# Rework of the kernel prologue: prompt loading by token chunk, input transposes in two token halves, and the PSUM banks and semaphores that serve them

A Trainium2 kernel in raw Bass, reviewed for correctness before it was run.

## The reference

~~~python
import jax, jax.numpy as jnp
from jax import lax
import numpy as np
D_MODEL = 1024
BATCH = 1
SEQ = 512
DEPTH = 2
DEC_BATCH = 8
DEC_SEQ = 4
PAST_LEN = 4096
PAGE_SIZE = 128
MIX_WIDTH = D_MODEL
H_GLA = 4
DV_GLA = (MIX_WIDTH // 2) // H_GLA
DK_GLA = DV_GLA // 2
GATE_RANK = 16
GATE_TEMP = 16.0
H_RET = 4
DK_RET = (MIX_WIDTH // 2) // H_RET
DV_RET = DK_RET
D_FF = ((8 * D_MODEL // 3 + 127) // 128) * 128
CHUNK = 64
ROPE_BASE = 10000.0
EPS = 1e-6
PROJ_SIZES = (H_GLA * DK_GLA, H_GLA * DK_GLA, H_GLA * DV_GLA, H_GLA * DV_GLA, GATE_RANK,
              H_RET * DK_RET, H_RET * DK_RET, H_RET * DV_RET, H_RET * DV_RET)
PROJ_COLS = sum(PROJ_SIZES)
kernel_name = "hymba_gla_retnet_macaron_step"
def rmsnorm(x, g):
    xf = x.astype(jnp.float32)
    y = xf * lax.rsqrt(jnp.mean(xf * xf, axis=-1, keepdims=True) + EPS)
    return (y * g.astype(jnp.float32)).astype(x.dtype)
def swiglu(x, w_gu, w_down):
    gate, up = jnp.split(x @ w_gu, 2, axis=-1)
    return (jax.nn.silu(gate) * up) @ w_down
def head_rmsnorm(o, g, dtype):
    B, T, H, dv = o.shape
    y = o * lax.rsqrt(jnp.mean(o * o, axis=-1, keepdims=True) + EPS)
    return (y.reshape(B, T, H * dv) * g.astype(jnp.float32)).astype(dtype)
def rotary(x, pos):
    half = x.shape[-1] // 2
    inv_freq = ROPE_BASE ** (-jnp.arange(half, dtype=jnp.float32) / half)
    ang = pos[:, None] * inv_freq[None, :]
    cos = jnp.cos(ang)[None, :, None, :]
    sin = jnp.sin(ang)[None, :, None, :]
    x1, x2 = x[..., :half], x[..., half:]
    return jnp.concatenate([x1 * cos - x2 * sin, x1 * sin + x2 * cos], axis=-1)
def to_chunks(x):
    B, T, H, d = x.shape
    n = -(-T // CHUNK)
    x = jnp.pad(x, ((0, 0), (0, n * CHUNK - T), (0, 0), (0, 0)))
    return x.reshape(B, n, CHUNK, H, d).transpose(1, 0, 3, 2, 4)
def from_chunks(o, T):
    n, B, H, C, d = o.shape
    return o.transpose(1, 0, 3, 2, 4).reshape(B, n * C, H, d)[:, :T]
def causal_mask():
    return jnp.tril(jnp.ones((CHUNK, CHUNK), dtype=bool))
def gla_chunk(S, inp):
    q, k, v, lg = inp
    b = jnp.cumsum(lg, axis=2)
    o_inter = jnp.einsum('bhtk,bhkv->bhtv', q * jnp.exp(b), S)
    diff = b[:, :, :, None, :] - b[:, :, None, :, :]
    decay = jnp.exp(jnp.where(causal_mask()[:, :, None], diff, -jnp.inf))
    A = jnp.einsum('bhtk,bhsk,bhtsk->bhts', q, k, decay)
    o = o_inter + jnp.einsum('bhts,bhsv->bhtv', A, v)
    b_last = b[:, :, -1:, :]
    S_new = jnp.exp(b_last[:, :, 0, :])[..., None] * S + jnp.einsum('bhsk,bhsv->bhkv', k * jnp.exp(b_last - b), v)
    return S_new, o
def ret_chunk(S, inp):
    q, k, v, lg = inp
    b = jnp.cumsum(lg[..., 0], axis=2)
    o_inter = jnp.exp(b)[..., None] * jnp.einsum('bhtk,bhkv->bhtv', q, S)
    D = jnp.exp(jnp.where(causal_mask(), b[:, :, :, None] - b[:, :, None, :], -jnp.inf))
    A = jnp.einsum('bhtk,bhsk->bhts', q, k) * D
    o = o_inter + jnp.einsum('bhts,bhsv->bhtv', A, v)
    b_last = b[:, :, -1:]
    S_new = jnp.exp(b_last[:, :, 0])[..., None, None] * S + jnp.einsum('bhsk,bhsv->bhkv', k * jnp.exp(b_last - b)[..., None], v)
    return S_new, o
def chunked_scan(step, S0, q, k, v, lg):
    T = q.shape[1]
    xs = tuple(to_chunks(a.astype(jnp.float32)) for a in (q, k, v, lg))
    S, o = lax.scan(step, S0.astype(jnp.float32), xs)
    return from_chunks(o, T), S
def mixer(h, pos, w_in, w_a2, b_a, gn_gla, gn_ret, w_out, s_gla, s_ret):
    B, T, _ = h.shape
    proj = h @ w_in
    offs, acc = [], 0
    for s in PROJ_SIZES[:-1]:
        acc += s
        offs.append(acc)
    q_a, k_a, v_a, g_a, a_lo, q_r, k_r, v_r, g_r = jnp.split(proj, offs, axis=-1)
    qa = q_a.reshape(B, T, H_GLA, DK_GLA) * (DK_GLA ** -0.5)
    ka = k_a.reshape(B, T, H_GLA, DK_GLA)
    va = v_a.reshape(B, T, H_GLA, DV_GLA)
    lg_a = jax.nn.log_sigmoid((a_lo @ w_a2 + b_a).astype(jnp.float32)).reshape(B, T, H_GLA, DK_GLA) / GATE_TEMP
    o_a, S_a = chunked_scan(gla_chunk, s_gla, qa, ka, va, lg_a)
    o_a = head_rmsnorm(o_a, gn_gla, h.dtype) * jax.nn.silu(g_a)
    qr = rotary(q_r.reshape(B, T, H_RET, DK_RET).astype(jnp.float32), pos)
    kr = rotary(k_r.reshape(B, T, H_RET, DK_RET).astype(jnp.float32), pos) * (DK_RET ** -0.5)
    vr = v_r.reshape(B, T, H_RET, DV_RET)
    log_gamma = jnp.log1p(-jnp.exp2(-5.0 - jnp.arange(H_RET, dtype=jnp.float32)))
    lg_r = jnp.broadcast_to(log_gamma[None, None, :, None], (B, T, H_RET, 1))
    o_r, S_r = chunked_scan(ret_chunk, s_ret, qr, kr, vr, lg_r)
    o_r = head_rmsnorm(o_r, gn_ret, h.dtype) * jax.nn.silu(g_r)
    out = jnp.concatenate([o_a, o_r], axis=-1) @ w_out
    return out, S_a.astype(s_gla.dtype), S_r.astype(s_ret.dtype)
def trunk(x, pos, s_gla, s_ret, norm_g, w1_gu, w1_down, w2_gu, w2_down,
          w_in, w_a2, b_a, gn_gla, gn_ret, w_out):
    new_gla, new_ret = [], []
    for l in range(DEPTH):
        n = norm_g[l]
        x = x + 0.5 * rmsnorm(swiglu(rmsnorm(x, n[0]), w1_gu[l], w1_down[l]), n[1])
        m, S_a, S_r = mixer(rmsnorm(x, n[2]), pos, w_in[l], w_a2[l], b_a[l], gn_gla[l], gn_ret[l], w_out[l],
                            s_gla[l], s_ret[l])
        x = x + rmsnorm(m, n[3])
        x = x + 0.5 * rmsnorm(swiglu(rmsnorm(x, n[4]), w2_gu[l], w2_down[l]), n[5])
        new_gla.append(S_a)
        new_ret.append(S_r)
    return x, jnp.stack(new_gla), jnp.stack(new_ret)
def setup_inputs(seed: int = 0) -> dict:
    key = jax.random.key(seed)
    ks = jax.random.split(key, 16)
    f = jnp.float32
    nrm = lambda k, shape, s: jax.random.normal(k, shape, f) * s
    return {
        "x_prompt": nrm(ks[0], (BATCH, SEQ, D_MODEL), 1.0),
        "x_sample": nrm(ks[1], (DEC_BATCH, DEC_SEQ, D_MODEL), 1.0),
        "state_gla": nrm(ks[2], (DEPTH, DEC_BATCH, H_GLA, DK_GLA, DV_GLA), 2.0),
        "state_ret": nrm(ks[3], (DEPTH, DEC_BATCH, H_RET, DK_RET, DV_RET), 2.0),
        "norm_g": 1.0 + nrm(ks[4], (DEPTH, 6, D_MODEL), 0.05),
        "w1_gu": nrm(ks[5], (DEPTH, D_MODEL, 2 * D_FF), D_MODEL ** -0.5),
        "w1_down": nrm(ks[6], (DEPTH, D_FF, D_MODEL), D_FF ** -0.5),
        "w2_gu": nrm(ks[7], (DEPTH, D_MODEL, 2 * D_FF), D_MODEL ** -0.5),
        "w2_down": nrm(ks[8], (DEPTH, D_FF, D_MODEL), D_FF ** -0.5),
        "w_in": nrm(ks[9], (DEPTH, D_MODEL, PROJ_COLS), D_MODEL ** -0.5),
        "w_a2": nrm(ks[10], (DEPTH, GATE_RANK, H_GLA * DK_GLA), GATE_RANK ** -0.5),
        "b_a": nrm(ks[11], (DEPTH, H_GLA * DK_GLA), 0.1),
        "gn_gla": 1.0 + nrm(ks[12], (DEPTH, H_GLA * DV_GLA), 0.05),
        "gn_ret": 1.0 + nrm(ks[13], (DEPTH, H_RET * DV_RET), 0.05),
        "w_out": nrm(ks[14], (DEPTH, MIX_WIDTH, D_MODEL), MIX_WIDTH ** -0.5),
    }
def reference(x_prompt, x_sample, state_gla, state_ret, norm_g, w1_gu, w1_down, w2_gu, w2_down,
              w_in, w_a2, b_a, gn_gla, gn_ret, w_out):
    params = (norm_g, w1_gu, w1_down, w2_gu, w2_down, w_in, w_a2, b_a, gn_gla, gn_ret, w_out)
    B, T, _ = x_prompt.shape
    zero_gla = jnp.zeros((DEPTH, B, H_GLA, DK_GLA, DV_GLA), x_prompt.dtype)
    zero_ret = jnp.zeros((DEPTH, B, H_RET, DK_RET, DV_RET), x_prompt.dtype)
    pos_p = jnp.arange(T, dtype=jnp.float32)
    y_prompt, gla_p, ret_p = trunk(x_prompt, pos_p, zero_gla, zero_ret, *params)
    Ts = x_sample.shape[1]
    pos_s = PAST_LEN + jnp.arange(Ts, dtype=jnp.float32)
    y_sample, gla_s, ret_s = trunk(x_sample, pos_s, state_gla, state_ret, *params)
    return (y_prompt, y_sample, gla_p, ret_p, gla_s, ret_s)
_drawn_inputs = setup_inputs
def setup_inputs(seed=0):
    import zlib
    import numpy as np
    out = dict(_drawn_inputs(seed))
    spreads = {}
    factors = {}
    for name, (base, spread) in spreads.items():
        noise = np.random.default_rng([zlib.crc32(name.encode()), seed]).standard_normal(out[name].shape)
        drawn = base * np.exp(spread * noise) if base else spread * noise
        out[name] = __import__('jax').numpy.asarray(drawn.astype(out[name].dtype))
    for name, factor in factors.items():
        out[name] = (out[name] * factor).astype(out[name].dtype)
    return out
~~~

## The kernel before

This version passed the check below.

Parts that the change does not touch are left out, as marked.

~~~python
from contextlib import ExitStack
import concourse.bass as bass
from concourse import mybir
F32 = mybir.dt.float32
F32R = mybir.dt.float32r
U8 = mybir.dt.uint8
ALU = mybir.AluOpType
ACT = mybir.ActivationFunctionType
AX = mybir.AxisListType
P = 128
EPS = 1e-6
LN_EXP = "natural_log_exp_and_others"
GATE_TEMP = 16.0
SPLIT_SLOTS = 4
UNITS = 4
UNIT_KT = 8
CH = 128
LEVELS = (64, 32, 16, 8, 4, 2, 1)
X_PARTS = 4
class Signal:
    def __init__(self, sem, per_layer):
        self.sem, self.per = sem, per_layer
    def at(self, l, i):
        return l * self.per + (i + 1)
def const_layout(HR, T, TS, NS):
    cols, at = {}, 0
    for name, n in (("ident", P), ("ones", P), ("eps", 1), ("cos", T), ("sin", T), ("decay_mask", HR * CH),
                    ("q_decay", HR * CH), ("k_decay", HR), ("k_decay_s", HR), ("decay_mask_s", HR * TS),
                    ("scan_keep", T), ("batch_mask", NS)):
        cols[name] = (at, at + n)
        at += n
    return cols, at
def trunk_kernel(nc, x_prompt, x_sample, state_gla, state_ret, norm_g, w1_gu, w1_down, w2_gu, w2_down,
                 w_in, w_a2, b_a, gn_gla, gn_ret, w_out, consts, masks,
                 y_prompt, y_sample, gla_p, ret_p, gla_s, ret_s, gammas):
    DEPTH, NS, HG, DKG, DV = state_gla.shape
    HR, DKR = state_ret.shape[2:4]
    TP, D = x_prompt.shape[1:]
    DS = x_sample.shape[1]
    TS = NS * DS
    T = TP + TS
    HALF = T // 2
    TA = 2 * CH
    TOK = (slice(0, TA), slice(TA, T))
    KD = D // P
    KP = KD // 2
    FF = w1_down.shape[1]
    KF = FF // P
    GR = w_a2.shape[1]
    NCH = TP // CH
    HA = HG + HR
    QT = HG * DKG // P
    NN = norm_g.shape[1]
    DOWN_KT = [(KF + UNITS - 1 - u) // UNITS for u in range(UNITS)]
    FULL_KT = [KD] * UNITS
    HELD_UNITS = (0, 1, 2)
    HELD = sum(DOWN_KT[u] for u in HELD_UNITS)
    cc, _ = const_layout(HR, T, TS, NS)
    V_GLA = DEPTH * NN * KD
    V_RET = V_GLA + DEPTH * HG
    V_BA = V_RET + DEPTH * HR
    NV = V_BA + DEPTH * QT
    GLA_V = 2 * HG * DKG
    GLA_G = GLA_V + HG * DV
    A_LO = GLA_G + HG * DV
    RET_Q = A_LO + GR
    RET_K = RET_Q + HR * DKR
    RET_V = RET_K + HR * DKR
    RET_G = RET_V + HR * DV
    IN_GROUPS = (("qk_a", 0), ("q_r", RET_Q), ("k_r", RET_K), ("v_a", GLA_V), ("v_r", RET_V),
                 ("g_a", GLA_G), ("g_r", RET_G))
    NIN = 1 + UNITS * len(IN_GROUPS)
    UP_GROUPS, DOWN_GROUPS, OUT_GROUPS = KF // 2, KD, KD // UNITS
    UP = (0, UP_GROUPS + DOWN_GROUPS + len(IN_GROUPS) + OUT_GROUPS)
    DOWN = (UP[0] + UP_GROUPS, UP[1] + UP_GROUPS)
    WIN = DOWN[0] + DOWN_GROUPS
    WOUT = WIN + len(IN_GROUPS)
    GROUPS = DOWN[1] + DOWN_GROUPS
    NL = len(LEVELS)
    SCAN_SLOT = 5
    STEPS = ["q", "k"] + list(range(NL))
    STEP_SLOTS = [6, 8, 10, 12, 14, 15, 16, 17, 18, 19]
    DIFF_SLOT = dict(zip(STEP_SLOTS, STEPS))
    PROD_SLOT = dict(zip(STEP_SLOTS[1:], STEPS))
    SCORE_SLOT = {t + 1: s for t, s in PROD_SLOT.items() if s not in ("q", "k")}
    SCORE_SLOT.update({21: NL, 22: NL + 1})
    TAKE_SLOT = {t + 1: n for t, n in SCORE_SLOT.items()}
    DIAG_SLOT = STEP_SLOTS[-1] + 1
    ROT0 = 1 + UNITS
    V_LAST = 5 * UNITS
    G0 = V_LAST + 1
    S = NCH
    QUADS = P // TS
    KR, KG = HR * P, QT * P
    IN_ORDER = (1, 2, 3, 0) + tuple(range(4, NIN))
    IN_BANK = [6, 0, 2, 4] + [2 * (t % 2) for t in range(4, NIN)]
    IN_SLOT_STEPS = {23: ("turn", 0), 24: ("scores", 0), 25: ("out", 0), 26: ("turn", 1)}
    HALF_STEPS = {"out": ("squares", "root"), "scores": ("scores", "state")}
    TURN_BANKS = (7, 4, 5)
    WARM_UP, AHEAD_OF_6 = 7, 4
    STATS_AT, SUMS_AT = (2, 2, 4), 3
    assert NCH == 4
    BANK0 = (4, 4, 0, 4, 0)
    BACK_BANKS = ((2, 3), (5, 7), (1, 3), (5, 7), (1, 3))
    BACK_S_AT = 6
    DELTAS_BEHIND = {1: (0, 1), 2: (2, 3), 3: (4,), 4: (5, 6), 5: (7,)}
    UPDATE_ORDER = tuple(range(HG, HA)) + tuple(range(HG))
    with ExitStack() as ctx:
        def sb(name, shape, dt=F32):
            return ctx.enter_context(nc.sbuf_tensor(name, shape, dt))
        def sem(name):
            return ctx.enter_context(nc.semaphore(name))
        def sig(name, per_layer):
            return Signal(sem(name), per_layer)
        def overlay(*tensors):
            out = []
            with ExitStack() as place:
                for name, shape, dt in tensors:
                    out.append(place.enter_context(nc.sbuf_tensor(name, shape, dt)))
# ... lines 120 to 129 left out
        tmp = sb("tmp", [P, 2, T])
        vecs = sb("vecs", [P, NV])
        chunk_decay = sb("chunk_decay", [P, QT, NCH + NS])
        s_gla = sb("s_gla", [P, 2, 2, QT, DV])
# ... lines 134 to 179 left out
        QW = NS * TS
# ... lines 181 to 184 left out
        ps = ctx.enter_context(nc.psum_tensor("ps", [P, 8, 512], F32))
        ps_row = ps.rearrange("p b c -> p (b c)")
        def pair(i):
            at = 2 * i * 512 + 512 - TA
            return ps_row[:, at:at + T]
        def bank_part(bank, a):
            return ps[:, bank, 512 - TA:512] if a == 0 else ps[:, bank + 1, 0:T - TA]
        ROOM = 512 - (T - TA)
        STATS_PLACE = ((slice(0, TA), ps[:, 0, 0:TA]), (slice(TA, TA + ROOM), ps[:, 1, T - TA:512]),
                       (slice(TA + ROOM, T), ps[:, 3, T - TA:T - TA + T - TA - ROOM]))
        def c(name, parts=P):
            a, b = cc[name]
            return cst[0:parts, a:b]
        ident, ones, eps = c("ident"), c("ones"), c("eps")
        cos, sin = c("cos"), c("sin")
        def gain(l, n, k):
            return vecs[:, bass.ds(l * (NN * KD) + (n * KD + k), 1)]
        def post_gain(l, q, k):
            return vecs[:, bass.ds(l * (NN * KD) + ((2 * q + 1) * KD + k), 1)]
        tables_spread = sem("tables_spread")
        tables_loaded, masks_loaded, x_loaded = sem("tables_loaded"), sem("masks_loaded"), [sem(f"x_loaded{i}") for i in range(X_PARTS)]
        loaded, vec_turned, vec_ready = sem("loaded"), sem("vec_turned"), sem("vec_ready")
        raw_ready = [sem(f"raw_ready{i}") for i in range(UNITS)]
        units_issued, mask_begun, sample_begun = sem("units_issued"), sem("mask_begun"), sem("sample_begun")
        hi_split = sem("hi_split")
        split_ready = [sem(f"split_ready{i}") for i in range(SPLIT_SLOTS)]
        split_used = [sem(f"split_used{i}") for i in range(SPLIT_SLOTS)]
        x_turned = sem("x_turned")
        s_zeroed = sem("s_zeroed")
        w_a2_loaded, a_loaded = sem("w_a2_loaded"), sem("a_loaded")
        a_high, a_split, a_done = sig("a_high", 1), sig("a_split", 1), sig("a_done", 1)
        xh_ready, xs_ready = sig("xh_ready", 3 * 2 * KD), sig("xs_ready", 3 * 2 * KD)
        xsq_ready, xsq_step, pre_sum = sig("xsq_ready", 3 * KP), sig("xsq_step", 3 * KP), sig("pre_sum", 3)
        out_part_done = sig("out_part_done", 4)
        part_done, held_used = sig("part_done", 2), sig("held_used", 2 * len(HELD_UNITS))
        pre_log, pre_ready = sig("pre_log", 3), sig("pre_ready", 3)
        Y_AT = (0, KD + 1, 2 * KD + 3)
        y_sq, y_read = sig("y_sq", 3 * KD + 4), sig("y_read", 3 * KD + 4)
        acc_step = sig("acc_step", 3 * (KD - 2))
        post_sum, post_log, post_ready = sig("post_sum", 3 * 2), sig("post_log", 3 * 2), sig("post_ready", 3 * 2)
        x_ready = sig("x_ready", 3 * 2 * KP)
        y_scaled = sig("y_scaled", 3 * 2 * KP)
        gate_scaled, up_scaled = sig("gate_scaled", 2 * KF), sig("up_scaled", 2 * KF)
        gate_silu, h_prod = sig("gate_silu", 2 * KF), sig("h_prod", 2 * KF)
# ... lines 229 to 237 left out
        NSTEP = NCH + 1
# ... lines 239 to 257 left out
        CONV = (slice(0, TA), slice(TA, TP), slice(TP, T))
        def head_gain(l, h):
            return vecs[:, bass.ds(l * HG + ((V_GLA if h < HG else V_RET - HG) + h), 1)]
        def wait(eng, signal, l, i):
            eng.wait_ge(signal.sem, signal.at(l, i))
        def split_slot(u, half):
            return 2 * (u % 2) + half
        def half_units(kt):
            return (0, 0, (kt + 1) // 2), (1, (kt + 1) // 2, kt // 2)
        UNIT_ORDER = tuple((u, half) for u in range(UNITS) for half in range(2))
        PAIR_ORDER = ((0, 0), (1, 0), (0, 1), (1, 1)) + UNIT_ORDER[4:]
        def wait_unit(eng, g, u):
            eng.wait_ge(split_used[split_slot(u, 1)], 2 * g + (u // 2 + 2))
        def wait_in_tile(eng, l, t):
            wait_unit(eng, l * GROUPS + (WIN + (t - 1) // UNITS), (t - 1) % UNITS)
        def y_buf(q):
            return y_out if q == 1 else y
        held_ends = [sum(DOWN_KT[:u + 1]) * 2 * P for u in HELD_UNITS]
        needs = [min(n for n, end in enumerate(held_ends) if end >= min((k + 1) * T, held_ends[-1])) for k in range(KD)]
        HELD_PLACE = {k: n for k, n in enumerate(needs) if k == 0 or n != needs[k - 1]}
        STATS_BEHIND = {(l, q): (l, q - 1) if q else (l - 1, 2) for l in range(DEPTH) for q in range(3) if l or q}
        def wait_x(eng, l, q, a, k):
            if l == 0 and q == 0:
                eng.wait_ge(x_ready.sem, k + 2)
            else:
                eng.wait_ge(x_ready.sem, X0 + (l * 3 + q - 1) * 2 * KP + a * KP + k // 2 + 1)
        THIRD_OWN, LAST_OWN = {2: w_third}, {2: w_third, 3: w_fourth}
        def weight_place(u, half, k0, n, keep, own=None):
            if own is not None:
                return own[:, k0:k0 + n, 0, :], own[:, k0:k0 + n, 1, :]
            if keep:
                at = sum(DOWN_KT[:u]) + k0
                return held[:, at:at + n, 0, :], held[:, at:at + n, 1, :]
            s = split_slot(u, half)
            return w_hi[:, s, 0:n, :], w_lo[:, s, 0:n, :]
        def ahead_of_wait(eng):
            eng.wait_ge(loaded, LOADS)
        YD = KD // 2
        W = YD * P
        X0 = KD + 1
        STATE_DMAS = (3 + QT + HR) * 16
        STATE_LOADS = (QT + HR) * 16
        LOADS = 6 * 16
        @block.sync
        def _(sp):
            sp.dma_start(cst[:, 0:cc["cos"][0]], consts[:, 0:cc["cos"][0]]).then_inc(loaded, 16)
            for i in range(X_PARTS):
                cols = slice(i * D // X_PARTS, (i + 1) * D // X_PARTS)
                sp.dma_start(x_tok[:, 0:NCH, cols], x_prompt[0, :, cols].rearrange("(c p) d -> p c d", p=P))\
                    .then_inc(x_loaded[i], 16)
            def unit(g, u, rows, kt):
                sp.wait_ge(split_ready[split_slot(u, 1)], 2 * g + (u // 2 + 1))
                sp.sem_inc(units_issued, 1)
                sp.dma_start(raw[:, u, 0:kt, :], rows.rearrange("(k p) m -> p k m", p=P)).then_inc(raw_ready[u], 16)
            def k_parts(g, w, l, cols, kts):
                k0 = 0
                for u in range(UNITS):
                    unit(g, u, w[l, k0 * P:(k0 + kts[u]) * P, cols], kts[u])
                    k0 += kts[u]
            def ffn(l, f, w_gu, w_down):
                with sp.Fori(0, UP_GROUPS) as i:
                    for u in range(UNITS):
                        unit(l * GROUPS + UP[f] + i, u, w_gu[l, :, bass.ds(i * (2 * P) + (u // 2 * P + u % 2 * FF), P)], KD)
                with sp.Fori(0, DOWN_GROUPS) as m:
                    k_parts(l * GROUPS + DOWN[f] + m, w_down, l, bass.ds(m * P, P), DOWN_KT)
            with sp.Fori(0, DEPTH) as l:
                ffn(l, 0, w1_gu, w1_down)
                for j, (_, col) in enumerate(IN_GROUPS):
                    for u in range(UNITS):
                        unit(l * GROUPS + (WIN + j), u, w_in[l, :, col + u * P:col + (u + 1) * P], KD)
                for j in range(OUT_GROUPS):
                    for u in range(UNITS):
                        unit(l * GROUPS + (WOUT + j), u, w_out[l, :, j * (UNITS * P) + u * P:j * (UNITS * P) + (u + 1) * P], KD)
                    if j == 0:
                        sp.wait_ge(in_read.sem, l * NIN + NIN)
                        for h in range(HR):
                            sp.dma_start(ret_state[:, h, :, :], state_ret[l, :, h].rearrange("b k v -> k b v"))\
                                .then_inc(states_loaded, 16)
                        for q in range(QT):
                            sp.dma_start(gla_state[:, q, :, :], state_gla[l, :, 2 * q:2 * q + 2]
                                         .rearrange("b p k v -> (p k) b v")).then_inc(states_loaded, 16)
                ffn(l, 1, w2_gu, w2_down)
            y_rows = y_prompt[0].rearrange("(c p) d -> p c d", p=P)
            sp.wait_ge(y_copied, 4)
            sp.dma_start(y_rows[:, 0:2, :], y_tok[:, 0:2, :]).then_inc(stored, 16)
            sp.wait_ge(y_copied, 6)
            sp.dma_start(y_rows[:, 2:4, 0:W], y_tok[:, 2:4, 0:W]).then_inc(stored, 16)
            sp.wait_ge(y_copied_dve, 2)
            sp.dma_start(y_rows[:, 2:4, W:2 * W], y_tok[:, 2:4, W:2 * W]).then_inc(stored, 16)
            sp.wait_ge(y_copied, 7)
            sp.wait_ge(y_copied_dve, 3)
            sp.dma_start(y_sample.rearrange("b t d -> (b t) d"), y_tok[0:TS, NCH, :]).then_inc(stored, 16)
            sp.wait_ge(stored, 4 * 16)
        @block.gpsimd
        def _(pool):
            for s in range(SPLIT_SLOTS):
                pool.sem_inc(split_ready[s], 2)
            pool.wait_ge(loaded, LOADS)
            def group(g, kts, order=UNIT_ORDER, keep=(), own={}):
                for i, (u, half) in enumerate(order):
# ... lines 358 to 368 left out
            def mask_queries(l):
                pool.wait_ge(tables_loaded, 16)
                wait(pool, o_ready, l, NCH - 2)
                pool.sem_inc(mask_begun, 1)
# ... lines 373 to 385 left out
            for l in range(DEPTH):
                for f in range(2):
# ... lines 388 to 393 left out
                    if f == 0:
# ... lines 395 to 401 left out
                        mask_queries(l)
                        group(l * GROUPS + WOUT, FULL_KT)
                        group(l * GROUPS + WOUT + 1, FULL_KT, own=LAST_OWN)
        @block.tensor
        def _(pe):
# ... lines 407 to 410 left out
            def products(wh, wl, hi, lo, kx, bank, start, stop, parts=(0, 1)):
                for n, (w, v) in enumerate(((wh, hi), (wh, lo), (wl, hi))):
                    for a in parts:
                        mm = pe.matmul(bank_part(bank, a), w, v[:, kx, TOK[a]], start=(start and n == 0),
                                       stop=(stop and n == 2))
                return mm
            def unit(g, u, kt, hi, lo, k0, bank, first, last, before_k=None, halves=(0, 1)):
                for half, h0, n in half_units(kt):
# ... lines 419 to 422 left out
                    for k in range(n):
                        if before_k:
                            before_k(k0 + h0 + k)
                        mm = products(w_hi[:, s, k, :], w_lo[:, s, k, :], hi, lo, k0 + h0 + k, bank, first and h0 + k == 0, last and h0 + k == kt - 1)
                    mm.then_inc(split_used[s], 1)
            def keep_clock_up(n, bank):
                for _ in range(n):
                    pe.matmul(ps[:, bank, 0:2 * P], ones, cst[:, 0:2 * P], start=True, stop=True)
            def pre_stats(l, q):
                wait(pe, xsq_step, l, q * KP + KP - 1)
                for cols, place in STATS_PLACE:
                    mm = pe.matmul(place, ones, x_sq[:, 0, cols], start=True, stop=True)
                mm.then_inc(pre_sum.sem, 1)
            def up_chunk(g, par):
                for j in range(2):
                    unit(g, 2 * par + j, KD, xs_hi, xs_lo, 0, 4 * par + 2 * j, True, True)
            def first_three(l, q, g0):
                for a in range(2):
                    for half, k0, n in half_units(KD):
                        if a == 0:
                            for j in range(2):
                                wait_split(g0, j, half)
                        for k in range(n):
                            if a == 0 and k0 + k == STATS_AT[q] and (l, q) in STATS_BEHIND:
                                post_stats(*STATS_BEHIND[l, q], 1)
                            wait(pe, xs_ready, l, (q * 2 + a) * KD + k0 + k)
                            for j in range(2):
                                s = split_slot(j, half)
                                mm = products(w_hi[:, s, k, :], w_lo[:, s, k, :], xs_hi, xs_lo, k0 + k, 2 * j,
                                              k0 + k == 0, k0 + k == KD - 1, parts=(a,))
                                if a == 1 and k == n - 1:
                                    mm.then_inc(split_used[s], 1)
                    for half, k0, n in half_units(KD):
# ... lines 456 to 458 left out
                            mm = products(w_third[:, k0 + k, 0, :], w_third[:, k0 + k, 1, :], xs_hi, xs_lo, k0 + k, 4,
                                          k0 + k == 0, k0 + k == KD - 1, parts=(a,))
                        if a == 1:
                            mm.then_inc(split_used[split_slot(2, half)], 1)
            def ffn(l, f):
                g0 = l * GROUPS + UP[f]
                if f == 1:
                    wait(pe, s_updated, l, HA - 1)
                elif l == 0:
                    keep_clock_up(WARM_UP, 6)
                first_three(l, 2 * f, g0)
                unit(g0, 3, KD, xs_hi, xs_lo, 0, 6, True, True,
                     before_k=lambda k: pre_stats(l, 2 * f) if k == SUMS_AT else None)
                with pe.Fori(1, UP_GROUPS) as i:
                    for par in range(2):
                        pe.wait_ge(up_scaled.sem, l * up_scaled.per + i * 2 + (f * KF + par - 1))
                        up_chunk(g0 + i, par)
                wait(pe, up_scaled, l, f * KF + KF - 2)
                def down_tile(m, par, before_k=None):
# ... lines 478 to 492 left out
            def last_down_tile(l, f):
                g = l * GROUPS + DOWN[f] + KD - 1
                starts = [sum(DOWN_KT[:u]) for u in range(UNITS)]
                for a, order in ((0, (0, 1, 2, 3)), (1, (3, 0, 1, 2))):
                    for u in order:
                        for half, h0, n in half_units(DOWN_KT[u]):
# ... lines 499 to 502 left out
                            for k in range(n):
                                kx = starts[u] + h0 + k
                                mm = products(wh[:, k, :], wl[:, k, :], h_hi, h_lo, kx, 2, u == order[0] and h0 + k == 0,
                                              u == order[-1] and h0 + k == DOWN_KT[u] - 1, parts=(a,))
                                if k == n - 1 and a == (0 if u in HELD_UNITS else 1):
# ... lines 508 to 772 left out
            def last_out_tiles(l):
# ... lines 774 to 793 left out
                part(3, 0, 0)
                part(3, 0, 1)
                part(3, 1, 0)
                wait(pe, y_read, l, Y_AT[1] + KD - 2)
                post_stats(l, 1, 0)
                part(3, 1, 1)
                part(2, 1, 0)
                part(2, 1, 1)
            pe.wait_ge(loaded, LOADS)
            pe.transpose(ps[:, 5, 0:NV], vec_rows[0:NV, :], ident[0:NV, 0:NV]).then_inc(vec_turned, 1)
            for d in range(KD):
                mm = pe.transpose(ps[:, 4, d * TS:(d + 1) * TS], x_tok[0:TS, NCH, d * P:(d + 1) * P], ident[0:TS, 0:TS])
            mm.then_inc(x_turned, 1)
            for d in range(KD):
                if d % (KD // X_PARTS) == 0:
                    pe.wait_ge(x_loaded[d // (KD // X_PARTS)], 16)
                if d == 2:
                    pe.wait_ge(vec_ready, 1)
                else:
                    pe.wait_ge(x_ready.sem, max(d - 1, 1))
                for c_ in range(NCH):
                    mm = pe.transpose(ps[:, TURN_BANKS[d % 3], c_ * P:(c_ + 1) * P], x_tok[:, c_, d * P:(d + 1) * P], ident)
                mm.then_inc(x_turned, 1)
            for l in range(DEPTH):
                ffn(l, 0)
                first_three(l, 1, l * GROUPS + WIN)
                gate_tile(l)
                for t in range(UNITS, NIN - 2):
                    in_tile(l, t)
                    if t == UNITS:
                        gate_logits(l)
                    if t in SCORE_SLOT:
# ... lines 826 to 843 left out
            for a in range(2):
# ... lines 845 to 848 left out
                for d in range(KD):
                    wait_x(pe, DEPTH, 0, a, d)
                    for c_ in range(2 * a, 2 * a + 2):
                        mm = pe.transpose(ps[:, 2 * c_ + d // YD, d % YD * P:(d % YD + 1) * P],
                                          x[:, d, c_ * P:(c_ + 1) * P], ident)
                    if d % YD == YD - 1:
                        mm.then_inc(y_turned, 1)
            pe.wait_ge(y_copied, 4)
            for d in range(KD):
                mm = pe.transpose(ps[0:TS, 2 * (d // YD), d % YD * P:(d % YD + 1) * P], x[:, d, TP:T], ident)
            mm.then_inc(y_turned, 1)
        @block.scalar
        def _(act):
# ... lines 862 to 871 left out
            def post_root(l, q, a):
                wait(act, post_sum, l, 2 * q + a)
                root(acc[:, TOK[a]], bank_part(4, a), 2 * q + a, post_log, post_ready, l)
            def split_high(g, u, kts, halves_of=(0, 1), keep=False, own=None):
                for half in halves_of:
                    if half == 0:
                        act.wait_ge(raw_ready[u], g * 16 + 16)
                    _, k0, n = half_units(kts[u])[half]
                    if not keep and own is None:
                        act.wait_ge(split_used[split_slot(u, half)], 2 * g + (u // 2 + 1))
                    hi, _ = weight_place(u, half, k0, n, keep, own)
                    act.activation(hi, raw[:, u, k0:k0 + n, :], ACT.Copy).then_inc(hi_split, 1)
            def split_in(l, t):
                if t < NIN:
                    split_high(l * GROUPS + (WIN + (t - 1) // UNITS), (t - 1) % UNITS, FULL_KT)
                else:
                    split_high(l * GROUPS + WOUT, t - NIN, FULL_KT)
            def first_group(l, q):
                return l * GROUPS + (UP[0], WIN, UP[1])[q]
            def pre_norm(l, q, first=0):
                g = first_group(l, q)
                for k in range(first, KD):
                    pre_high(l, q, 0, k)
                    if l == 0 and q == 0 and 1 <= k <= 4:
                        split_high(g, (k - 1) % 2, FULL_KT, ((k - 1) // 2,))
                if l == 0 and q == 0:
                    act.dma_start(cst[:, cc["cos"][0]:], consts[:, cc["cos"][0]:]).then_inc(tables_loaded, 16)
                    act.dma_start(mask_rows[:, :], masks).then_inc(masks_loaded, 16)
                if (l, q) in STATS_BEHIND:
                    post_root(*STATS_BEHIND[l, q], 1)
                if q != 2:
                    split_high(g, 2, FULL_KT, own=w_third)
                for k in range(KD):
                    pre_high(l, q, 1, k)
                    if k % 4 == 3:
                        pre_square(l, q, k // 2 - 1)
                        pre_square(l, q, k // 2)
                split_high(g, 3, FULL_KT)
                if q != 1:
                    split_high(g + 1, 0, FULL_KT)
                if q == 0:
                    act.dma_start(a_raw[:, :, :], w_in[l, :, A_LO:A_LO + GR].rearrange("(k p) m -> p k m", p=P))\
# ... lines 914 to 917 left out
                wait(act, pre_sum, l, q)
                for cols, place in STATS_PLACE:
                    o = act.activation(rstd_pre[:, cols], place, ACT.Ln, bias=eps, scale=1.0 / D)
                o.then_inc(pre_log.sem, 1)
                wait(act, pre_log, l, q)
                act.activation(rstd_pre[:, :], rstd_pre[:, :], ACT.Exp, scale=-0.5).then_inc(pre_ready.sem, 1)
            def up_pair(l, f, i, next_kts, units=((0, 1), (2, 3))):
                for par in range(2):
                    at = l * gate_scaled.per + i * 2 + (f * KF + par + 1)
                    act.wait_ge(gate_scaled.sem, at)
                    act.activation(tmp[:, 0, :], tmp[:, 0, :], ACT.Silu).then_inc(gate_silu.sem, 1)
                    act.wait_ge(h_prod.sem, at)
                    act.activation(h_hi[:, bass.ds(i * 2 + par, 1), :], tmp[:, 0:1, :], ACT.Copy).then_inc(hh_ready.sem, 1)
                    for u in units[par]:
                        split_high(l * GROUPS + UP[f] + i + 1, u, next_kts)
            def up(l, f):
                act.preload_act_table(ACT.Silu)
# ... lines 935 to 950 left out
            def split_behind(l, q, g0, m):
# ... lines 952 to 957 left out
                elif m + 2 < KD:
                    split_high(g0 + (m + 2) // UNITS, (m + 2) % UNITS, FULL_KT, (1,), own=w_fourth)
            def evict(l, q, m, cols=slice(0, T)):
                tile = pair((2 if q == 1 else 0) + m % 2)[:, cols]
                if m >= 2:
                    wait(act, acc_step, l, q * (KD - 2) + max(m - 2, 1) - 1)
                act.activation(sq[:, m % 2, cols], tile, ACT.Square).then_inc(y_sq.sem, 1)
                act.activation(y_buf(q)[:, m, cols], tile, ACT.Copy, scale=post_gain(l, q, m))\
                    .then_inc(y_read.sem, 1)
# ... lines 967 to 1082 left out
                if h >= HG:
                    wait(act, s_updated, l, i)
                    act.dma_start(ret_s[l, :, h - HG].rearrange("b k v -> k b v"), ret_state[:, h - HG, :, :])\
                        .then_inc(states_stored, 16)
                elif h % 2:
                    wait(act, s_updated, l, i)
                    act.dma_start(gla_s[l, :, h - 1:h + 1].rearrange("b p k v -> (p k) b v"),
                                  gla_state[:, h // 2, :, :]).then_inc(states_stored, 16)
            act.preload_act_table_set(LN_EXP)
            act.dma_start(x_tok[0:TS, NCH, :], x_sample.rearrange("b t d -> (b t) d")).then_inc(loaded, 16)
            for row, v in ((0, norm_g.rearrange("l n (k p) -> (l n k) p", p=P)),
                           (V_GLA, gn_gla.rearrange("l (k p) -> (l k) p", p=P)),
                           (V_RET, gn_ret.rearrange("l (k p) -> (l k) p", p=P)),
                           (V_BA, b_a.rearrange("l (k p) -> (l k) p", p=P))):
                act.dma_start(vec_rows[row:row + v.shape[0], :], v).then_inc(loaded, 16)
            act.wait_ge(vec_turned, 1)
            act.activation(vecs[:, :], ps[:, 5, 0:NV], ACT.Copy).then_inc(vec_ready, 1)
            act.wait_ge(vec_ready, 1)
            for l in range(DEPTH):
                for n in (1, 5):
                    g = vecs[:, (l * NN + n) * KD:(l * NN + n + 1) * KD]
                    act.activation(g, g, ACT.Copy, scale=0.5).then_inc(vec_ready, 1)
            for l in range(DEPTH):
                pre_norm(l, 0, 4 if l else 0)
                up(l, 0)
                post_norm(l, 0, l * GROUPS + DOWN[0], down_unit)
                pre_norm(l, 1, 4)
                for t in range(UNITS + 1, SCAN_SLOT + 2):
                    split_in(l, t)
                wait(act, z_ready, l, 0)
                for q in range(QT):
                    o = act.activation(e_buf[:, q, :], pair(2 + q), ACT.Abs,
# ... lines 1115 to 1177 left out
        def _(dve):
            def pre_low(l, q, a, k):
                wait(dve, xh_ready, l, (2 * q + a) * KD + k)
                dve.scalar_tensor_tensor(out=xs_lo[:, k, TOK[a]], in0=x[:, k, TOK[a]], scalar=gain(l, 2 * q, k),
                                         in1=xs_hi[:, k, TOK[a]].bitcast(F32), op0=ALU.mult, op1=ALU.subtract)\
                   .then_inc(xs_ready.sem, 1)
            def add_x_squares(l, q):
                for n, (to, frm, size, ready, step) in enumerate(((0, 2, 2, 1, None), (4, 6, 2, 3, None), (0, 4, 2, None, 1),
                                                                  (0, 1, 1, None, 2))):
                    if ready is not None:
                        wait(dve, xsq_ready, l, q * KP + ready)
                    if step is not None:
                        wait(dve, xsq_step, l, q * KP + step)
                    dve.tensor_tensor(x_sq[:, to:to + size, :], x_sq[:, to:to + size, :], x_sq[:, frm:frm + size, :], ALU.add)\
                       .then_inc(xsq_step.sem, 1)
            def up(l, f):
                with dve.Fori(0, UP_GROUPS) as i:
                    for par in range(2):
# ... lines 1196 to 1200 left out
                        dve.tensor_tensor(tmp[:, 1, :], pair(2 * par + 1), rstd_pre[:, :], ALU.mult)\
                           .then_inc(up_scaled.sem, 1)
                        dve.wait_ge(gate_silu.sem, at)
                        dve.wait_ge(up_scaled.sem, at)
                        dve.tensor_tensor(tmp[:, 0, :], tmp[:, 0, :], tmp[:, 1, :], ALU.mult).then_inc(h_prod.sem, 1)
                        dve.wait_ge(hh_ready.sem, at)
                        tile = bass.ds(i * 2 + par, 1)
                        dve.tensor_tensor(h_lo[:, tile, :], tmp[:, 0:1, :], h_hi[:, tile, :].bitcast(F32), ALU.subtract)\
                           .then_inc(h_ready.sem, 1)
                        dve.wait_ge(h_ready.sem, at)
            def add_squares(l, q, m):
                if m == 0 or m == KD - 1:
# ... lines 1213 to 1219 left out
            def residual(l, q, pre=None):
# ... lines 1221 to 1223 left out
                for a in range(2):
# ... lines 1225 to 1230 left out
                    def add_y(j):
                        wait(dve, y_scaled, l, (2 * q + a) * KP + j)
                        xj = x[:, 2 * j:2 * j + 2, TOK[a]]
                        dve.tensor_tensor(xj, xj, y_buf(q)[:, 2 * j:2 * j + 2, TOK[a]], ALU.add).then_inc(x_ready.sem, 1)
                    for j in (0, 2):
                        scale_y(j)
# ... lines 1237 to 1451 left out
            def update_sample_state(l, i):
# ... lines 1453 to 1455 left out
                if h < HG:
                    rows, q = slice(h % 2 * DKG, (h % 2 + 1) * DKG), h // 2
                    for b in range(NS):
                        o = dve.scalar_tensor_tensor(out=gla_state[rows, q, b, :], in0=gla_state[rows, q, b, :],
# ... lines 1460 to 1467 left out
            def dve_step(l, kind, c_):
# ... lines 1469 to 1472 left out
                elif kind == "state":
                    update_states(l, c_)
                elif kind == "squares":
                    sum_squares(l, c_)
                elif kind == "root":
                    norm_outputs(l, c_)
                else:
                    gate_outputs(l, c_)
            dve.wait_ge(loaded, LOADS)
            dve.wait_ge(x_turned, 1)
            dve.tensor_copy(x[:, :, TP:T], ps[:, 4, 0:KD * TS].rearrange("p (d t) -> p d t", t=TS)).then_inc(x_ready.sem, 1)
            for d in range(KD):
                dve.wait_ge(x_turned, d + 2)
                dve.tensor_copy(x[:, d, 0:TP], ps[:, TURN_BANKS[d % 3], :]).then_inc(x_ready.sem, 1)
                if d >= 2:
                    pre_low(0, 0, 0, d - 2)
            pre_low(0, 0, 0, KD - 2)
            pre_low(0, 0, 0, KD - 1)
            for k in range(KD):
                pre_low(0, 0, 1, k)
            add_x_squares(0, 0)
            dve.memset(s_gla.rearrange("p n h q v -> p (n h q v)"), 0.0).then_inc(s_zeroed, 1)
            dve.wait_ge(s_zeroed, 1)
            dve.wait_ge(masks_loaded, 16)
            dve.tensor_copy(msk[:, :], mask_rows[:, :])
            dve.wait_ge(tables_loaded, 16)
            for i in range(1, QUADS):
                for name in ("k_decay_s", "batch_mask"):
# ... lines 1501 to 1503 left out
            for l in range(DEPTH):
# ... lines 1505 to 1508 left out
                for t in IN_ORDER:
                    if t == IN_ORDER[0]:
                        wait(dve, pre_ready, l, 1)
                        dve.wait_ge(tables_loaded, 16)
                    if t in TAKE_SLOT:
                        take_scores(l, TAKE_SLOT[t])
# ... lines 1515 to 1598 left out
_INS = ["x_prompt", "x_sample", "state_gla", "state_ret", "norm_g", "w1_gu", "w1_down", "w2_gu", "w2_down",
        "w_in", "w_a2", "b_a", "gn_gla", "gn_ret", "w_out"]
PAST_LEN = 4096
ROPE_BASE = 10000.0
def _tables(np, HR, DKR, TP, NS, DS):
    TS = NS * DS
    T = TP + TS
# ... lines 1606 to 1614 left out
    pos = np.concatenate([np.arange(TP), np.tile(PAST_LEN + np.arange(DS), NS)]).astype(np.float32)
# ... lines 1616 to 1641 left out
def kernel(**inputs):
# ... lines 1643 to 1649 left out
    DEPTH, NS, HG, DKG, DV = given["state_gla"].shape
    HR, DKR = given["state_ret"].shape[2:4]
    B, TP, D = given["x_prompt"].shape
    DS = given["x_sample"].shape[1]
    given["consts"], given["masks"], gammas = _tables(_np, HR, DKR, TP, NS, DS)
    for name, a in given.items():
        arrays[f"in_{name}_dram"] = a
        args.append(nc.dram_tensor(f"in_{name}_dram", a.shape, _mybir.dt.from_np(a.dtype), kind="ExternalInput").ap())
    outs = [(B, TP, D), (NS, DS, D), (DEPTH, B, HG, DKG, DV), (DEPTH, B, HR, DKR, DV),
            (DEPTH, NS, HG, DKG, DV), (DEPTH, NS, HR, DKR, DV)]
    for i, shape in enumerate(outs):
        args.append(nc.dram_tensor(f"out_{i}_dram", shape, F32, kind="ExternalOutput").ap())
# ... lines 1662 to 1665 left out
~~~

## The change

The prologue used to load the prompt in column slices and turn all 512 tokens of each feature tile before the first projection could run far. The change loads whole 128-token chunks. It turns the first two chunks at once so that the `a == 0` half of the first up-projection can start, and turns the sample tokens and the last two chunks behind the first half of those matmuls. Each PSUM bank now holds two feature tiles by 256 tokens, so DVE takes two tiles per copy. The sample load leaves `loaded`, and ACT issues the last two chunk loads once the first two have landed.

~~~diff
--- before.py
+++ after.py
@@ -15,9 +15,8 @@
 UNITS = 4
 UNIT_KT = 8
 CH = 128
 LEVELS = (64, 32, 16, 8, 4, 2, 1)
-X_PARTS = 4
 class Signal:
     def __init__(self, sem, per_layer):
         self.sem, self.per = sem, per_layer
     def at(self, l, i):
@@ -95,9 +94,9 @@
     IN_ORDER = (1, 2, 3, 0) + tuple(range(4, NIN))
     IN_BANK = [6, 0, 2, 4] + [2 * (t % 2) for t in range(4, NIN)]
     IN_SLOT_STEPS = {23: ("turn", 0), 24: ("scores", 0), 25: ("out", 0), 26: ("turn", 1)}
     HALF_STEPS = {"out": ("squares", "root"), "scores": ("scores", "state")}
-    TURN_BANKS = (7, 4, 5)
+    TURN_BANKS = ((4, 5, 6, 7), (5, 6, 7, 3))
     WARM_UP, AHEAD_OF_6 = 7, 4
     STATS_AT, SUMS_AT = (2, 2, 4), 3
     assert NCH == 4
     BANK0 = (4, 4, 0, 4, 0)
@@ -201,10 +200,11 @@
             return vecs[:, bass.ds(l * (NN * KD) + (n * KD + k), 1)]
         def post_gain(l, q, k):
             return vecs[:, bass.ds(l * (NN * KD) + ((2 * q + 1) * KD + k), 1)]
         tables_spread = sem("tables_spread")
-        tables_loaded, masks_loaded, x_loaded = sem("tables_loaded"), sem("masks_loaded"), [sem(f"x_loaded{i}") for i in range(X_PARTS)]
+        tables_loaded, masks_loaded, x_loaded = sem("tables_loaded"), sem("masks_loaded"), [sem(f"x_loaded{i}") for i in range(NCH)]
         loaded, vec_turned, vec_ready = sem("loaded"), sem("vec_turned"), sem("vec_ready")
+        sample_loaded = sem("sample_loaded")
         raw_ready = [sem(f"raw_ready{i}") for i in range(UNITS)]
         units_issued, mask_begun, sample_begun = sem("units_issued"), sem("mask_begun"), sem("sample_begun")
         hi_split = sem("hi_split")
         split_ready = [sem(f"split_ready{i}") for i in range(SPLIT_SLOTS)]
@@ -277,9 +277,9 @@
         HELD_PLACE = {k: n for k, n in enumerate(needs) if k == 0 or n != needs[k - 1]}
         STATS_BEHIND = {(l, q): (l, q - 1) if q else (l - 1, 2) for l in range(DEPTH) for q in range(3) if l or q}
         def wait_x(eng, l, q, a, k):
             if l == 0 and q == 0:
-                eng.wait_ge(x_ready.sem, k + 2)
+                eng.wait_ge(x_ready.sem, a * (KP + 1) + k // 2 + 1)
             else:
                 eng.wait_ge(x_ready.sem, X0 + (l * 3 + q - 1) * 2 * KP + a * KP + k // 2 + 1)
         THIRD_OWN, LAST_OWN = {2: w_third}, {2: w_third, 3: w_fourth}
         def weight_place(u, half, k0, n, keep, own=None):
@@ -296,16 +296,14 @@
         W = YD * P
         X0 = KD + 1
         STATE_DMAS = (3 + QT + HR) * 16
         STATE_LOADS = (QT + HR) * 16
-        LOADS = 6 * 16
+        LOADS = 5 * 16
         @block.sync
         def _(sp):
             sp.dma_start(cst[:, 0:cc["cos"][0]], consts[:, 0:cc["cos"][0]]).then_inc(loaded, 16)
-            for i in range(X_PARTS):
-                cols = slice(i * D // X_PARTS, (i + 1) * D // X_PARTS)
-                sp.dma_start(x_tok[:, 0:NCH, cols], x_prompt[0, :, cols].rearrange("(c p) d -> p c d", p=P))\
-                    .then_inc(x_loaded[i], 16)
+            for c_ in range(NCH // 2):
+                sp.dma_start(x_tok[:, c_, :], x_prompt[0, c_ * P:(c_ + 1) * P, :]).then_inc(x_loaded[c_], 16)
             def unit(g, u, rows, kt):
                 sp.wait_ge(split_ready[split_slot(u, 1)], 2 * g + (u // 2 + 1))
                 sp.sem_inc(units_issued, 1)
                 sp.dma_start(raw[:, u, 0:kt, :], rows.rearrange("(k p) m -> p k m", p=P)).then_inc(raw_ready[u], 16)
@@ -435,11 +433,30 @@
                 mm.then_inc(pre_sum.sem, 1)
             def up_chunk(g, par):
                 for j in range(2):
                     unit(g, 2 * par + j, KD, xs_hi, xs_lo, 0, 4 * par + 2 * j, True, True)
+            def turn_inputs(j, a):
+                for d in (2 * j, 2 * j + 1):
+                    for c_ in range(2 * a, 2 * a + 2):
+                        at = (d % 2 * 2 + c_ % 2) * P
+                        mm = pe.transpose(ps[:, TURN_BANKS[a][j], at:at + P], x_tok[:, c_, d * P:(d + 1) * P], ident)
+                mm.then_inc(x_turned, 1)
+            def turn_others():
+                pe.wait_ge(sample_loaded, 16)
+                pe.wait_ge(vec_ready, 1)
+                for d in range(KD):
+                    mm = pe.transpose(ps[:, 1, d * TS:(d + 1) * TS], x_tok[0:TS, NCH, d * P:(d + 1) * P], ident[0:TS, 0:TS])
+                mm.then_inc(x_turned, 1)
+                for c_ in range(NCH // 2, NCH):
+                    pe.wait_ge(x_loaded[c_], 16)
+                pe.wait_ge(x_ready.sem, KP)
+                for j in range(KP):
+                    turn_inputs(j, 1)
             def first_three(l, q, g0):
                 for a in range(2):
                     for half, k0, n in half_units(KD):
+                        if (l, q, a, half) == (0, 0, 0, 1):
+                            turn_others()
                         if a == 0:
                             for j in range(2):
                                 wait_split(g0, j, half)
                         for k in range(n):
@@ -464,9 +481,9 @@
                 g0 = l * GROUPS + UP[f]
                 if f == 1:
                     wait(pe, s_updated, l, HA - 1)
                 elif l == 0:
-                    keep_clock_up(WARM_UP, 6)
+                    keep_clock_up(WARM_UP, 2)
                 first_three(l, 2 * f, g0)
                 unit(g0, 3, KD, xs_hi, xs_lo, 0, 6, True, True,
                      before_k=lambda k: pre_stats(l, 2 * f) if k == SUMS_AT else None)
                 with pe.Fori(1, UP_GROUPS) as i:
@@ -799,22 +816,13 @@
                 part(3, 1, 1)
                 part(2, 1, 0)
                 part(2, 1, 1)
             pe.wait_ge(loaded, LOADS)
-            pe.transpose(ps[:, 5, 0:NV], vec_rows[0:NV, :], ident[0:NV, 0:NV]).then_inc(vec_turned, 1)
-            for d in range(KD):
-                mm = pe.transpose(ps[:, 4, d * TS:(d + 1) * TS], x_tok[0:TS, NCH, d * P:(d + 1) * P], ident[0:TS, 0:TS])
-            mm.then_inc(x_turned, 1)
-            for d in range(KD):
-                if d % (KD // X_PARTS) == 0:
-                    pe.wait_ge(x_loaded[d // (KD // X_PARTS)], 16)
-                if d == 2:
-                    pe.wait_ge(vec_ready, 1)
-                else:
-                    pe.wait_ge(x_ready.sem, max(d - 1, 1))
-                for c_ in range(NCH):
-                    mm = pe.transpose(ps[:, TURN_BANKS[d % 3], c_ * P:(c_ + 1) * P], x_tok[:, c_, d * P:(d + 1) * P], ident)
-                mm.then_inc(x_turned, 1)
+            pe.transpose(ps[:, 0, 0:NV], vec_rows[0:NV, :], ident[0:NV, 0:NV]).then_inc(vec_turned, 1)
+            for c_ in range(NCH // 2):
+                pe.wait_ge(x_loaded[c_], 16)
+            for j in range(KP):
+                turn_inputs(j, 0)
             for l in range(DEPTH):
                 ffn(l, 0)
                 first_three(l, 1, l * GROUPS + WIN)
                 gate_tile(l)
@@ -891,10 +899,11 @@
             def pre_norm(l, q, first=0):
                 g = first_group(l, q)
                 for k in range(first, KD):
                     pre_high(l, q, 0, k)
-                    if l == 0 and q == 0 and 1 <= k <= 4:
-                        split_high(g, (k - 1) % 2, FULL_KT, ((k - 1) // 2,))
+                    if l == 0 and q == 0 and k % 4 == 3:
+                        for u in range(2):
+                            split_high(g, u, FULL_KT, (k // 4,))
                 if l == 0 and q == 0:
                     act.dma_start(cst[:, cc["cos"][0]:], consts[:, cc["cos"][0]:]).then_inc(tables_loaded, 16)
                     act.dma_start(mask_rows[:, :], masks).then_inc(masks_loaded, 16)
                 if (l, q) in STATS_BEHIND:
@@ -1088,21 +1097,24 @@
                     wait(act, s_updated, l, i)
                     act.dma_start(gla_s[l, :, h - 1:h + 1].rearrange("b p k v -> (p k) b v"),
                                   gla_state[:, h // 2, :, :]).then_inc(states_stored, 16)
             act.preload_act_table_set(LN_EXP)
-            act.dma_start(x_tok[0:TS, NCH, :], x_sample.rearrange("b t d -> (b t) d")).then_inc(loaded, 16)
             for row, v in ((0, norm_g.rearrange("l n (k p) -> (l n k) p", p=P)),
                            (V_GLA, gn_gla.rearrange("l (k p) -> (l k) p", p=P)),
                            (V_RET, gn_ret.rearrange("l (k p) -> (l k) p", p=P)),
                            (V_BA, b_a.rearrange("l (k p) -> (l k) p", p=P))):
                 act.dma_start(vec_rows[row:row + v.shape[0], :], v).then_inc(loaded, 16)
+            act.dma_start(x_tok[0:TS, NCH, :], x_sample.rearrange("b t d -> (b t) d")).then_inc(sample_loaded, 16)
             act.wait_ge(vec_turned, 1)
             act.activation(vecs[:, :], ps[:, 5, 0:NV], ACT.Copy).then_inc(vec_ready, 1)
             act.wait_ge(vec_ready, 1)
             for l in range(DEPTH):
                 for n in (1, 5):
                     g = vecs[:, (l * NN + n) * KD:(l * NN + n + 1) * KD]
                     act.activation(g, g, ACT.Copy, scale=0.5).then_inc(vec_ready, 1)
+            for c_ in range(NCH // 2, NCH):
+                act.wait_ge(x_loaded[c_ - NCH // 2], 16)
+                act.dma_start(x_tok[:, c_, :], x_prompt[0, c_ * P:(c_ + 1) * P, :]).then_inc(x_loaded[c_], 16)
             for l in range(DEPTH):
                 pre_norm(l, 0, 4 if l else 0)
                 up(l, 0)
                 post_norm(l, 0, l * GROUPS + DOWN[0], down_unit)
@@ -1478,17 +1490,23 @@
                     norm_outputs(l, c_)
                 else:
                     gate_outputs(l, c_)
             dve.wait_ge(loaded, LOADS)
-            dve.wait_ge(x_turned, 1)
-            dve.tensor_copy(x[:, :, TP:T], ps[:, 4, 0:KD * TS].rearrange("p (d t) -> p d t", t=TS)).then_inc(x_ready.sem, 1)
-            for d in range(KD):
-                dve.wait_ge(x_turned, d + 2)
-                dve.tensor_copy(x[:, d, 0:TP], ps[:, TURN_BANKS[d % 3], :]).then_inc(x_ready.sem, 1)
-                if d >= 2:
-                    pre_low(0, 0, 0, d - 2)
-            pre_low(0, 0, 0, KD - 2)
-            pre_low(0, 0, 0, KD - 1)
+            def take_inputs(j, a):
+                dve.wait_ge(x_turned, a * (KP + 1) + j + 1)
+                dve.tensor_copy(x[:, 2 * j:2 * j + 2, 2 * a * CH:2 * (a + 1) * CH],
+                                ps[:, TURN_BANKS[a][j], :].rearrange("p (d t) -> p d t", d=2)).then_inc(x_ready.sem, 1)
+            take_inputs(0, 0)
+            take_inputs(1, 0)
+            for j in range(KP):
+                pre_low(0, 0, 0, 2 * j)
+                pre_low(0, 0, 0, 2 * j + 1)
+                if j + 2 < KP:
+                    take_inputs(j + 2, 0)
+            dve.wait_ge(x_turned, KP + 1)
+            dve.tensor_copy(x[:, :, TP:T], ps[:, 1, 0:KD * TS].rearrange("p (d t) -> p d t", t=TS)).then_inc(x_ready.sem, 1)
+            for j in range(KP):
+                take_inputs(j, 1)
             for k in range(KD):
                 pre_low(0, 0, 1, k)
             add_x_squares(0, 0)
             dve.memset(s_gla.rearrange("p n h q v -> p (n h q v)"), 0.0).then_inc(s_zeroed, 1)
~~~

## The check

The check is the build for the chip, then a run in the instruction-level simulator with its race detector on. The run must end, and the outputs must be finite and agree with the reference within bounds. The ways it can end:

A. it passes
B. a data race: two accesses to the same memory (SBUF, PSUM or DRAM) that nothing orders, a PSUM bank conflict among them
C. a semaphore race: a wait that different increments can meet, or an increment or clear that is not ordered with a wait and can change what the wait sees
D. deadlock or hang: instructions wait on each other for ever, whether the build finds the cycle, the simulator stops, or the run times out
E. NaN or inf turns up in an output or on the way
F. wrong values: finite, but they differ from the reference by more than the check allows
G. a read of memory that was never written or still holds another tile's data, or an access out of bounds
H. the build refuses the kernel: no space, an operand or instruction that the hardware rules do not allow, or a check of the builder such as low-precision accumulation
I. the chip stops the program with an error

## The review, before the run

**Vector rows through PSUM (least trusted).** PE now turns the gain rows into bank 0: `pe.transpose(ps[:, 0, 0:NV], vec_rows[0:NV, :], ...).then_inc(vec_turned, 1)`. The consumer on ACT is unchanged: `act.wait_ge(vec_turned, 1)`, then `act.activation(vecs[:, :], ps[:, 5, 0:NV], ACT.Copy)`. NV is 96 + 8 + 8 + 4 = 116, so ACT reads columns 0:116 of bank 5 while the data is in bank 0.

Nothing writes bank 5 before `vec_turned`; `keep_clock_up(WARM_UP, 2)` uses bank 2 and comes later. The first writer is `turn_inputs(1, 0)`, since `TURN_BANKS[0][1]` is 5. Its two `d` values and two `c_` values fill columns 0:512.

Before that write PE waits only for `loaded`, `x_loaded[0]` and `x_loaded[1]`. The old guard, `if d == 2: pe.wait_ge(vec_ready, 1)`, protected bank 5. The new `vec_ready` wait sits in `turn_others`, long after `turn_inputs(1, 0)`. ACT's read is ordered only after the bank 0 transpose, so ACT's read and PE's write of bank 5 are unordered in both directions. The Trainium skill's PSUM page says a TensorE write and a ScalarE access to one bank and quadrant at once is a collision.

By time, ACT probably reads first, because PE has four bank 4 transposes to do, and perhaps a wait on `x_loaded[1]`. The read then sees never-written PSUM, and `vecs` feeds every gain. If the simulator stops on that read, the failure shows as E or G before PE's later write exposes the race. In either order the values are wrong.

**Other PSUM banks.**
- Banks 4 to 7, first half: the second-half turns into 5, 6, 7 and 3 wait for `x_ready` at KP = 4, which is after all four first-half copies. Safe.
- Bank 1: the sample transposes fill 8 × 32 = 256 columns. `first_three` reaches bank 1 only at `a == 1`, behind `xs_ready`, which follows the DVE copy. Safe.
- Bank 3 is likewise written by matmuls only at `a == 1`. Bank 4 is reused for unit 2 after `turn_others`. Safe.
- Open accumulations in banks 0 and 2 (`a == 0`) share no bank with the interposed transposes into 1, 5, 6, 7 and 3. Their written-bits survive.
- Warm-up moves from bank 6 to bank 2, because bank 6 now holds inputs. Safe.

**Counts.**
- `x_turned`: 4 + 1 + 4. DVE waits for j+1, then KP+1 = 5, then 5+j+1. Matches.
- `x_ready`: 4 + 1 + 4 = 9 = `X0`. `wait_x` asks for k//2+1, then 5 + k//2 + 1. Matches, and the `a == 1` values cover the sample copy at count 5.
- `loaded`: one SP DMA and four ACT DMAs, 5 × 16 = `LOADS`. The sample has its own semaphore, and each prompt chunk has its own.

**Deadlock.** ACT issues chunks 2 and 3 after chunks 0 and 1 land and before `pre_norm`, so `turn_others` can proceed. ACT splits units 0 and 1, half 0, at k = 3 and half 1 at k = 7. These need only the four initial slots. The order (0,0), (1,0), (0,1), (1,1) is the same as before, so `hi_split` counts still match. DVE can always deliver the x tiles ACT needs for `pre_high`, since `take_inputs` runs two pairs ahead. No cycle found.

**Shapes and dtypes.** `take_inputs` copies 2 × 256 fp32 from one 512-column bank. The offset `(d % 2 * 2 + c_ % 2) * P` matches the `(d t)` view. Token ranges 0:256 and 256:512 plus the sample range cover T = 544. The changed operands give the build no reason to refuse.

The unordered bank 5 accesses are the strongest reading. The first-read timing leaves real weight on G and E.

A 0.02, B 0.45, C 0.01, D 0.01, E 0.22, F 0.03, G 0.25, H 0.005, I 0.005

Forecast: B

## The result

The version read memory that it had not written, or went out of bounds.

~~~text
RuntimeError: Attempt to read data for psum tensor ps (id: 1) accessed memory that's uninitialized
~~~

## The repair

A later version passed the same check. Against the failing version:

~~~diff
--- before.py
+++ after.py
@@ -1099,19 +1099,19 @@
                                   gla_state[:, h // 2, :, :]).then_inc(states_stored, 16)
             act.preload_act_table_set(LN_EXP)
             for row, v in ((0, norm_g.rearrange("l n (k p) -> (l n k) p", p=P)),
                            (V_GLA, gn_gla.rearrange("l (k p) -> (l k) p", p=P)),
                            (V_RET, gn_ret.rearrange("l (k p) -> (l k) p", p=P)),
                            (V_BA, b_a.rearrange("l (k p) -> (l k) p", p=P))):
                 act.dma_start(vec_rows[row:row + v.shape[0], :], v).then_inc(loaded, 16)
             act.dma_start(x_tok[0:TS, NCH, :], x_sample.rearrange("b t d -> (b t) d")).then_inc(sample_loaded, 16)
             act.wait_ge(vec_turned, 1)
-            act.activation(vecs[:, :], ps[:, 5, 0:NV], ACT.Copy).then_inc(vec_ready, 1)
+            act.activation(vecs[:, :], ps[:, 0, 0:NV], ACT.Copy).then_inc(vec_ready, 1)
             act.wait_ge(vec_ready, 1)
             for l in range(DEPTH):
                 for n in (1, 5):
                     g = vecs[:, (l * NN + n) * KD:(l * NN + n + 1) * KD]
                     act.activation(g, g, ACT.Copy, scale=0.5).then_inc(vec_ready, 1)
             for c_ in range(NCH // 2, NCH):
                 act.wait_ge(x_loaded[c_ - NCH // 2], 16)
                 act.dma_start(x_tok[:, c_, :], x_prompt[0, c_ * P:(c_ + 1) * P, :]).then_inc(x_loaded[c_], 16)
             for l in range(DEPTH):
~~~

## Why

The change moved the turned gain rows to another PSUM bank on the writing engine only. PE now issues `pe.transpose(ps[:, 0, 0:NV], vec_rows[0:NV, :], ident[0:NV, 0:NV]).then_inc(vec_turned, 1)`. ACT still runs `act.wait_ge(vec_turned, 1)` followed by `act.activation(vecs[:, :], ps[:, 5, 0:NV], ACT.Copy).then_inc(vec_ready, 1)`. The semaphore reports that bank 0 is ready, and ACT then reads bank 5.

NV is 96 + 8 + 8 + 4 = 116, so the read covers columns 0:116 of bank 5. In the version before the change, both lines named bank 5.

Nothing writes bank 5 ahead of that read in any enforced order. PE's program after the gain transpose is the two waits on `x_loaded[0]` and `x_loaded[1]`, then `turn_inputs(0, 0)`, then `turn_inputs(1, 0)`. `TURN_BANKS[0][0]` is 4, so the first call fills bank 4 with four transposes. `TURN_BANKS[0][1]` is 5, so the second call is the first writer of bank 5.

ACT has only `vec_turned` to wait for, and PE raises it before any of this. ACT reached the read while bank 5 was still unwritten, and the simulator stopped with "Attempt to read data for psum tensor ps (id: 1) accessed memory that's uninitialized".

The same mismatch leaves a second hazard. The old code held PE's first prompt write to bank 5 with `if d == 2: pe.wait_ge(vec_ready, 1)`. In the new code PE first waits for `vec_ready` in `turn_others`, after all four calls `turn_inputs(j, 0)`. ACT's read of bank 5 and PE's write to it are therefore unordered. Had PE come first, ACT would have taken prompt data as gains.

The repair changes one operand: ACT reads `ps[:, 0, 0:NV]`. This cures the fault. `vec_turned` now orders the read after the write it announces, and ACT no longer touches bank 5 here, so the unordered pair disappears too.

The next write to bank 0 in the code shown is the matmul of tile 0 in `first_three`. It waits for `xs_ready`. DVE raises that in `pre_low` after `xh_ready`, which tracks the high parts `pre_norm` makes on ACT. ACT reaches `pre_norm` only after its copy of the gains and `act.wait_ge(vec_ready, 1)`. Bank 0 is therefore not overwritten early.

Everything else in the change is the same in the failing and the passing version. That covers the token-chunk loads, `sample_loaded`, the `x_turned` and `x_ready` counts, the other banks, the warm-up bank and the split order. None of it caused the failure.

The message names the tensor `ps` but not the instruction or bank. The one-operand repair identifies the read. The evidence does not show whether the race detector would have reported the bank 5 pair had the run gone on.

## On a chip

Yes, though nothing was run on a chip: by the code, ACT would load `vecs` from bank 5, which holds either whatever was left there or prompt data, and those gains feed the norms, so the outputs would be wrong. The Trainium skill's PSUM page says PSUM contents are not reset between kernels in a process, so no error need appear. It also says a ScalarE read that overlaps a TensorE write in one bank and quadrant raises a collision error and mostly returns wrong data.

## The review in hindsight

The review named the cause exactly: "ACT reads columns 0:116 of bank 5 while the data is in bank 0." It found this by setting the changed transpose beside its unchanged consumer. It then chose B, while the result is G, to which it gave 0.25.

Its own timing argued for G. It wrote that "ACT probably reads first, because PE has four bank 4 transposes to do", and that if the simulator stops on that read, the failure shows "as E or G before PE's later write exposes the race". It split 0.47 for that earlier event between E and G, so B, at 0.45, stayed the largest single weight.

The code favoured the read. Between `vec_turned` and the read ACT has no further wait. PE must pass two `x_loaded` waits and turn four tiles into bank 4 before it first writes bank 5. In the simulator a read of never-written PSUM fails at the read itself, without needing the second access of the pair.

The bank, count and deadlock checks agree with the repaired version, which kept all those lines and passed.

## What to carry to other kernels

When a change moves a buffer to another PSUM bank, list every producer and consumer of that buffer and check that each names the new bank. A semaphore between them proves only that the producer ran, not that the consumer reads the same place. When a misplaced read is also unordered with a write, work out which comes first: the simulator reports a read of PSUM that arrives before any write as uninitialized memory. Also check whether the guard that protected the old bank from its next writer has been moved or dropped.
